# A change to a kernel

A Trainium2 kernel in raw Bass. Each change is traced through the code before it is run; then its result is given, and at the end why.

## The inputs

From the reference program:

~~~python
D_MODEL = 1024
BATCH = 1
SEQ = 512
DEPTH = 1
HEAD_DIM = 64
LRU_WIDTH = D_MODEL // 2
LRU_BLOCKS = 8
LRU_BLOCK_DIM = LRU_WIDTH // LRU_BLOCKS
CONV_WIDTH = 4
LRU_C = 8.0
NSA_HEADS = D_MODEL // 128
NSA_KV_HEADS = 2
NSA_GROUP = NSA_HEADS // NSA_KV_HEADS
NSA_WIDTH = NSA_HEADS * HEAD_DIM
NSA_KV_WIDTH = NSA_KV_HEADS * HEAD_DIM
CMP_LEN = 32
CMP_STRIDE = 16
SLC_LEN = 64
N_SELECT = 16
WINDOW = 512
SLC_Q_CHUNK = 32
FOX_HEADS = D_MODEL // 128
FOX_WIDTH = FOX_HEADS * HEAD_DIM
Q_BLOCK = 128
D_MIX = LRU_WIDTH + NSA_WIDTH + FOX_WIDTH
IN_SPLITS = (LRU_WIDTH, LRU_WIDTH,
             NSA_WIDTH, NSA_KV_WIDTH, NSA_KV_WIDTH, NSA_KV_WIDTH, NSA_KV_WIDTH, NSA_KV_WIDTH, NSA_KV_WIDTH,
             3 * NSA_HEADS, NSA_WIDTH,
             FOX_WIDTH, FOX_WIDTH, FOX_WIDTH, FOX_HEADS, FOX_WIDTH)
D_IN = sum(IN_SPLITS)
IN_OFFSETS = tuple(int(o) for o in np.cumsum(IN_SPLITS)[:-1])
NORM_EPS = 1e-6
NEG_INF = -1e30
FORCE_SCORE = 1e9
def setup_inputs(seed: int = 0) -> dict:
    key = jax.random.key(seed)
    ks = jax.random.split(key, 22)
    f32 = jnp.float32
    def nrm(k, shape, scale):
        return jax.random.normal(k, shape, f32) * scale
    L = DEPTH
    a0 = jax.random.uniform(ks[10], (L, LRU_WIDTH), f32, 0.9, 0.999)
    return {
        'x': nrm(ks[0], (BATCH, SEQ, D_MODEL), 1.0),
        'norm_g': 1.0 + nrm(ks[1], (L, D_MODEL), 0.1),
        'w_in': nrm(ks[2], (L, D_MODEL, D_IN), D_MODEL ** -0.5),
        'w_out': nrm(ks[3], (L, D_MIX, D_MODEL), D_MIX ** -0.5),
        'conv_w': nrm(ks[4], (L, CONV_WIDTH, LRU_WIDTH), CONV_WIDTH ** -0.5),
        'conv_b': nrm(ks[5], (L, LRU_WIDTH), 0.02),
        'lru_wa': nrm(ks[6], (L, LRU_BLOCKS, LRU_BLOCK_DIM, LRU_BLOCK_DIM), LRU_BLOCK_DIM ** -0.5),
        'lru_ba': nrm(ks[7], (L, LRU_WIDTH), 0.1),
        'lru_wx': nrm(ks[8], (L, LRU_BLOCKS, LRU_BLOCK_DIM, LRU_BLOCK_DIM), LRU_BLOCK_DIM ** -0.5),
        'lru_bx': nrm(ks[9], (L, LRU_WIDTH), 0.1),
        'lru_lambda': jnp.log(a0) - jnp.log1p(-a0),
        'nsa_q_g': 1.0 + nrm(ks[11], (L, HEAD_DIM), 0.1),
        'nsa_k_g': 1.0 + nrm(ks[12], (L, 3, HEAD_DIM), 0.1),
        'cmp_pe_k': nrm(ks[13], (L, CMP_LEN, HEAD_DIM), 0.1),
        'cmp_pe_v': nrm(ks[14], (L, CMP_LEN, HEAD_DIM), 0.1),
        'cmp_wk': nrm(ks[15], (L, CMP_LEN, HEAD_DIM, HEAD_DIM), (CMP_LEN * HEAD_DIM) ** -0.5),
        'cmp_wv': nrm(ks[16], (L, CMP_LEN, HEAD_DIM, HEAD_DIM), (CMP_LEN * HEAD_DIM) ** -0.5),
        'nsa_gate_b': nrm(ks[17], (L, 3 * NSA_HEADS), 0.1),
        'fox_q_g': 1.0 + nrm(ks[18], (L, HEAD_DIM), 0.1),
        'fox_k_g': 1.0 + nrm(ks[19], (L, HEAD_DIM), 0.1),
        'fox_f_b': 2.0 + nrm(ks[20], (L, FOX_HEADS), 0.5),
    }
def setup_inputs(seed=0):
    import zlib
    import numpy as np
    out = dict(_drawn_inputs(seed))
    spreads = {}
    factors = {'conv_b': 3.551,
     'lru_ba': 8.0,
     'lru_bx': 8.0,
     'nsa_q_g': 8.0,
     'nsa_k_g': 8.0,
     'cmp_pe_k': 8.0,
     'cmp_pe_v': 3.499,
     'nsa_gate_b': 8.0,
     'fox_q_g': 5.491,
     'fox_k_g': 5.369}
    for name, (base, spread) in spreads.items():
        noise = np.random.default_rng([zlib.crc32(name.encode()), seed]).standard_normal(out[name].shape)
        drawn = base * np.exp(spread * noise) if base else spread * noise
        out[name] = jnp.asarray(drawn.astype(out[name].dtype))
    for name, factor in factors.items():
        out[name] = (out[name] * factor).astype(out[name].dtype)
    return out
~~~

## The kernel

This version passes the check below. Parts that the changes do not touch are left out, as marked.

~~~python
from contextlib import ExitStack
import numpy as np
import concourse.bass as bass
from concourse import mybir
F32 = mybir.dt.float32
F32R = mybir.dt.float32r
BF16 = mybir.dt.bfloat16
ACT = mybir.ActivationFunctionType
ALU = mybir.AluOpType
AX = mybir.AxisListType
P = 128
SEQ, D = 512, 1024
HD = 64
KT = D // P
NT = SEQ // P
LRU_T = 512 // P
# ... lines 17 to 27 left out
CHUNKS = ([("u", j) for j in range(4)] + [("kc", 0), ("vc", 0), ("ks", 0), ("kw", 0)]
          + [("nq", j) for j in range(4)] + [("vn", j) for j in range(3)] + [("zl", j) for j in range(4)]
          + [("fq", j) for j in range(4)] + [("fk", 0), ("vf", 0), ("vf", 1)] + [("fk", j) for j in range(1, 4)]
          + [("vf", 2), ("vf", 3)] + [("zn", j) for j in range(4)] + [("zf", j) for j in range(4)])
N_IN = len(CHUNKS)
N_STREAM = N_IN + ET
AT = {x: c for c, x in enumerate(CHUNKS)}
NSA_NORMED = 6
NORMED = [c for c, (kind, _) in enumerate(CHUNKS) if kind in ("ks", "kw", "nq", "fq", "fk")]
TOKEN_MAJOR = {"vn": 3, "vf": 2}
FG_W = HEADS + 3 * HEADS
VN_W = 2 * KVH * HD + FG_W
VN_P = VN_W // TOKEN_MAJOR["vn"]
NSA_END = AT["zl", 3] + 1
# ... lines 42 to 47 left out
S_RING, P_RING, M_RING, R_RING = 4, 6, 8, 4
KEYS = 3 * P
PT_W = (NT - 1) * KEYS + NT * P
MIDDLE = 3
COLS = {"u": 0, "zl": 512, "nq": 1024, "kc": 1536, "vc": 1664, "ks": 1792, "vs": 1920, "kw": 2048, "vw": 2176,
        "gl": 2304, "zn": 2328, "fq": 2840, "fk": 3352, "vf": 3864, "fl": 4376, "zf": 4384}
CH = {}
_at = 0
for _n, _w in (("norm_g", KT), ("conv_w", CONV * LRU_T), ("conv_b", LRU_T), ("ba", LRU_T), ("bx", 2 * LRU_T),
               ("lam", LRU_T), ("nq_g", 1), ("fq_g", 1), ("ks_g", 1), ("kw_g", 1), ("fk_g", 1), ("kcmp_g", 1),
               ("fg_b", FG_W), ("pe_k", CMP_LEN // 2), ("pe_v", CMP_LEN // 2)):
    CH[_n] = _at
    _at += _w
# ... lines 61 to 68 stand in the diff
POOL_SQUARES, ACT_SQUARES, VECTOR_SQUARES = (0, 1), (2, 3, 4, 5), (6, 7)
X_PARTS = KT // 2
QUARTER = P // NT
WARM_UP = 12
GATES_AT = {("u", 2): 0, ("u", 3): 1, ("kc", 0): 3}
GAIN = {"ks": "ks_g", "kw": "kw_g", "nq": "nq_g", "fq": "fq_g", "fk": "fk_g"}
def program(nc, xT, x_tok, w_in, w_out, chan, const, lru_w, cmp_w, out):
    ctx = ExitStack()
    with ctx:
        def sem(name):
            return ctx.enter_context(nc.semaphore(name))
        def sb(name, shape, dt=F32, where=ctx):
            return where.enter_context(nc.sbuf_tensor(name, shape, dt))
# ... lines 82 to 94 left out
        y_lru = sb("y_lru", [P, LRU_T, SEQ])
# ... lines 96 to 101 left out
        eps1, eps64, one1, half_eps = small[:, 0:1], small[:, 1:2], small[:, 2:3], small[:, 3:5]
        csp = sb("csp", [P, 2, LRU_T])
# ... lines 104 to 116 left out
        v_blocks = sb("v_blocks", [P, KVH, GROUP * HD])
        cmp_stat = sb("cmp_stat", [P, 3, HEADS])
        with ExitStack() as v:
            xh = sb("xh", [P, KT, SEQ], F32R, v)
            xl = sb("xl", [P, KT, SEQ], F32R, v)
            with ExitStack() as m:
                q_nsa = sb("q_nsa", [P, HEADS, SEQ], F32R, m)
                k_nsa = sb("k_nsa", [P, 2 * KVH, 2, SEQ], F32R, m)
                cmp_w_sb = sb("cmp_w_sb", [P, 2, CMP_STRIDE // 2, 2 * HD], F32, m)
                kv_pair = sb("kv_pair", [P, 2, KVH + 1, SEQ], F32, m)
                with ExitStack() as w:
# ... lines 128 to 136 stand in the diff
                    k_cmp_w = sb("k_cmp_w", [HD, KVH, CMP_PAD], F32, w)
                    cmp_late = sb("cmp_late", [HD, KVH + 1, CMP_PAD], F32, w)
                    lru_w_sb = sb("lru_w_sb", [P, 2, LRU_T, HD], F32, w)
                    kv_cm = sb("kv_cm", [P, 2, SEQ], F32, w)
                with ExitStack() as w:
                    v_fox = sb("v_fox", [P, NT, HEADS * HD], F32, w)
                    o_fox = sb("o_fox", [P, HEADS // 2, SEQ], F32, w)
                    probs = sb("probs", [P, P_RING - 2, SEQ], F32, w)
                    with ExitStack() as p:
                        parts_fox = sb("parts_fox", [P, 4, SEQ], F32R, p)
                    pT = sb("pT", [P, 2, 2, PT_W], F32, w)
# ... lines 148 to 169 left out
        wh_ready, wl_ready, w_used = sem("wh_ready"), sem("wl_ready"), sem("w_used")
        xh_ready, xl_ready, x_sq = sem("xh_ready"), sem("xl_ready"), sem("x_sq")
        x_sq_pool, x_sq_act, sel_set, zeros_ready = sem("x_sq_pool"), sem("x_sq_act"), sem("sel_set"), sem("zeros_ready")
        x_sum, rms_seed, rms_ready = sem("x_sum"), sem("rms_seed"), sem("rms_ready")
        rstd_spread, rcol_ready, rstd_ready = sem("rstd_spread"), sem("rcol_ready"), sem("rstd_ready")
        small_consts = sem("small_consts")
        proj_done, proj_read = sem("proj_done"), sem("proj_read")
        pad_ready = sem("pad_ready")
        conv_first, conv_done = sem("conv_first"), sem("conv_done")
        lru_gates, lru_sig, lru_tau = sem("lru_gates"), sem("lru_sig"), sem("lru_tau")
        lam_act, csp_ready = sem("lam_act"), sem("csp_ready")
# ... lines 181 to 186 stand in the diff
        kv_shifted = [sem("kv_shifted_k"), sem("kv_shifted_v")]
        pe_placed, cmp_prod, cmp_moved = sem("pe_placed"), sem("cmp_prod"), sem("cmp_moved")
        cmp_evac, cmp_sq, cmp_mean, cmp_std = sem("cmp_evac"), sem("cmp_sq"), sem("cmp_mean"), sem("cmp_std")
        k_cmp_n, k_cmp_hr, k_cmp_ready = sem("k_cmp_n"), sem("k_cmp_hr"), sem("k_cmp_ready")
        v_cmp_T, v_cmp_ready = sem("v_cmp_T"), sem("v_cmp_ready")
        sq_ready, sq_high, sq_low = sem("sq_ready"), sem("sq_high"), sem("sq_low")
        norm_mean, norm_seed = sem("norm_mean"), sem("norm_seed")
        c_placed, zeros_placed = [sem(f"c_placed{i}") for i in range(HEADS // 2)], sem("zeros_placed")
        q_placed, fox_consts = [sem(f"q_placed{i}") for i in range(HEADS // 2)], sem("fox_consts")
        normed, h_ready, l_ready, stacked = sem("normed"), sem("h_ready"), sem("l_ready"), sem("stacked")
        cmp_s, cmp_shift, cmp_exp, cmp_p = sem("cmp_s"), sem("cmp_shift"), sem("cmp_exp"), sem("cmp_p")
# ... lines 198 to 207 left out
            def link(ins):
                n[0] += 1
                ins.then_inc(s, 1)
                eng().wait_ge(s, n[0])
# ... lines 212 to 214 left out
        def width(c):
            return KT * VN_P if c < N_IN and CHUNKS[c][0] == "vn" else D
        def proj_bank(unit):
            first = max(proj_units(c) for c in (0, NSA_END, FOX_END) if proj_units(c) <= unit)
# ... lines 219 to 225 left out
            return NORMED.index(c)
        def stack_copies(c):
            return 4 * c
        def norm_parts(c):
            return parts_nsa if nth_normed(c) < NSA_NORMED else parts_fox
        tile_sel = o_nsa[:, 0, :].rearrange("p (t q) -> p t q", t=NT)
        rms, rms_sq, rms_w = (work[:, i * P:(i + 1) * P] for i in range(3))
        def x_square(k):
            return o_nsa[:, k + 1, :] if k < NT - 1 else y_lru[:, k - (NT - 1), :] if k < KT - 1 else sq[:, :]
        def wait_x(eng, k):
# ... lines 236 to 241 stand in the diff
            return slice((1 - s) * HD, (1 - s) * HD + 3)
        def query_and_ones(h):
            if h // 2 in Q_SLOT:
                return wl[:, Q_SLOT[h // 2] % HL, h % 2 * SEQ:(h % 2 + 1) * SEQ]
            return q_first[:, h % 2, :]
        def wait_slot(eng, c):
            k = c - HL
            if k >= N_IN:
                eng.wait_ge(w_used, k - N_IN + 1)
            elif k >= 0:
# ... lines 252 to 282 left out
        def split_outputs(e):
            order = [x for i in range(4, 8) for x in older_outputs(i) + ((LRU_T + i - 1,) if i > 4 else ())]
            return (order + [LRU_T + 7]).index(e) + 1
        def z_raw(i):
            return qr[:, i % 2, :] if i < 4 else probs[:, i - 4, :]
# ... lines 288 to 291 left out
        def output_tile(e):
            if e < LRU_T:
                return lambda y: y[:, e, :], y_lru[:, e, :]
            i = e - LRU_T
# ... lines 296 to 307 left out
        def probs_of(u, a, b):
            slot = u % P_RING
            spare = {P_RING - 2: work, P_RING - 1: std}
            return spare[slot][:, a:b] if slot in spare else probs[:, slot, a:b]
# ... lines 312 to 323 left out
        def _(sp):
# ... lines 325 to 331 left out
            def stack(c):
                kind, j = CHUNKS[c]
# ... lines 334 to 337 left out
                for s in range(2):
                    own, other = half_of(s), half_of(1 - s)
                    if kind in ("nq", "fq"):
                        q = (q_nsa if kind == "nq" else q_fox)[:, 2 * j + s, :]
                        copies = ((q[own, :], parts[own, 2, :]), (q[other, :], parts[own, 3, :]))
                    elif kind == "fk":
                        k = k_fox[:, 2 * j + s, :, :]
                        copies = ((k[own, :, :], parts[own, 2:4, :]), (k[other, 0, :], parts[own, 2, :]))
                    else:
                        k = k_nsa[:, s + (KVH if kind == "kw" else 0), :, :]
# ... lines 348 to 350 left out
            def place_queries(i):
                if i == 0:
                    sp.wait_ge(stacked, 16 * stack_copies(nth_normed(AT["fq", 1]) + 1))
# ... lines 354 to 400 left out
            for c in range(4, N_STREAM + 6):
# ... lines 402 to 413 left out
                if k == AT["fq", 2]:
# ... lines 415 to 417 left out
                if k == AT["vf", 3]:
# ... lines 419 to 429 left out
        def _(pool):
# ... lines 431 to 435 left out
            nc.gpsimd.memset(one1, 1.0).then_inc(small_consts, 1)
            nc.gpsimd.memset(ones, 1.0).then_inc(ones_ready, 1)
            nc.gpsimd.memset(mask_row[:, 0:SEQ - P], 0.0)
            for k in POOL_SQUARES:
                wait_x(pool, k)
                nc.gpsimd.tensor_tensor(x_square(k), x_raw[:, k, :], x_raw[:, k, :], ALU.mult).then_inc(x_sq_pool, 1)
# ... lines 442 to 457 left out
            for j in range(LRU_T):
                nc.gpsimd.memset(u_pad[j][:, 0:CONV - 1], 0.0).then_inc(pad_ready, 1)
            def scale_probs(first, last):
                for u in range(first, last):
# ... lines 462 to 465 left out
                    gate = gates[:, t, HEADS + 3 * h + b:HEADS + 3 * h + b + 1] if group == "nsa" else one1
                    nc.gpsimd.tensor_scalar(p, p, rcp[:, q % R_RING, u % 2:u % 2 + 1], gate,
                                            ALU.mult, ALU.mult).then_inc(p_scaled, 1)
# ... lines 469 to 472 left out
        def _(act):
            link = chain(lambda: act, "act_chain")
            def split_ahead(c):
                if c + AHEAD != AT["vn", 2]:
# ... lines 477 to 485 left out
            def rsqrt_seed(x, scale, y, y2, w, rows=P):
                big = scale != 1.0
                link(act.activation(y, x, ACT.Ln, bias=(eps64 if big else eps1)[0:rows, :], scale=scale))
                link(act.activation(y, y, ACT.Exp, scale=-0.5))
                act.activation(y2, y, ACT.Square)
                return act.activation(w, x, ACT.Identity, bias=half_eps[0:rows, int(big):int(big) + 1],
                                      scale=-0.5 * scale)
            def before(c):
                kind, j = CHUNKS[c]
                if kind == "u":
                    act.wait_ge(proj_read, proj_units(c) + 1)
                    if j == 0:
                        act.wait_ge(pad_ready, LRU_T)
                    act.activation(xc[j][:, :], u_pad[j][:, 0:SEQ], ACT.Identity, bias=ch("conv_b", j),
                                   scale=ch("conv_w", j)).then_inc(conv_first, 1)
# ... lines 501 to 508 left out
            def zl_sigmoid(j):
# ... lines 510 to 512 left out
                act.activation(zl_gated(j), y_lru[:, j, :], ACT.Sigmoid).then_inc(zl_sig, 1)
            def lru_sigmoids(j):
# ... lines 515 to 517 left out
                    act.activation(tau[j][:, :], gate_banks(j)[0][:, :], ACT.Sigmoid, bias=ch("ba", j)).then_inc(lru_sig, 1)
                    for b in range(2):
                        own, other = half_of(b), half_of(1 - b)
                        act.activation(ig[j][own, :], gate_banks(j)[1][other, :], ACT.Sigmoid,
                                       bias=ch("bx", 2 * j + b)[other]).then_inc(lru_sig, 1)
                    act.wait_ge(lru_sig, 3 * j + 3)
                    act.activation(tau[j][:, :], tau[j][:, :], ACT.Tanh,
                                   scale=csp[:, 0, j:j + 1]).then_inc(lru_tau, 1)
            def norm_seeds(c):
                kind = CHUNKS[c][0]
                if c in NORMED:
                    n = nth_normed(c)
                    act.wait_ge(norm_mean, n + 1)
                    eighth = kind in ("nq", "fq")
                    if n >= 1:
                        act.wait_ge(normed, n)
                    link(act.activation(std[:, :], norm_bank(n), ACT.Ln, bias=eps64 if eighth else eps1,
                                        scale=64.0 if eighth else 1.0))
                    link(act.activation(std[:, :], std[:, :], ACT.Exp, scale=-0.5))
                    act.activation(work[:, :], std[:, :], ACT.Square).then_inc(norm_seed, 1)
            def norm_high(c):
                kind, j = CHUNKS[c]
                if c in NORMED:
                    n = nth_normed(c)
                    act.wait_ge(normed, n + 1)
                    if n >= 1:
                        act.wait_ge(stacked, 16 * stack_copies(n))
                    act.activation(norm_parts(c)[:, 2, :], qr[:, n % 2, :], ACT.Copy).then_inc(h_ready, 1)
            def lru_roots(js):
# ... lines 547 to 559 stand in the diff
                    act.wait_ge(cmp_evac, 1)
                act.activation(cmp_late[:, :, :], half_windows(i)[HD:P], ACT.Copy).then_inc(cmp_moved, 1)
            def read_tokens(c, first, last):
                kind, j = CHUNKS[c]
                if kind not in TOKEN_MAJOR or j % TOKEN_MAJOR[kind]:
                    return
# ... lines 566 to 572 stand in the diff
                    act.wait_ge(proj_done, unit + 1)
                    dst = v_nsa[:, t, :] if kind == "vn" else v_fox[:, t, j * P:(j + 2) * P]
                    act.activation(dst, proj_bank(unit)[:, 0:VN_W if kind == "vn" else 2 * P], ACT.Copy,
                                   scale=rstd_col[:, t:t + 1]).then_inc(proj_read, 1)
            def gate_exps():
                act.wait_ge(fg_sum, 1)
                act.activation(gates[:, :, HEADS:], fg[:, :, HEADS:], ACT.Exp, scale=-1.0).then_inc(fg_act, 1)
                act.activation(gates[:, :, 0:HEADS], fg[:, :, 0:HEADS], ACT.Abs).then_inc(fg_act, 1)
                act.wait_ge(fg_act, 2)
                link(act.activation(gates[:, :, 0:HEADS], gates[:, :, 0:HEADS], ACT.Exp, scale=-1.0))
                act.activation(gates[:, :, 0:HEADS], gates[:, :, 0:HEADS], ACT.Ln, bias=one1).then_inc(fg_act, 1)
            def zeros_and_ones():
# ... lines 585 to 589 left out
                for h in range(2):
                    act.wait_ge(fox_consts, h + 1)
                    rows = const_rows(h)
                    act.activation(query_and_ones(h)[rows, :], one1[rows, :].broadcast_to([3, SEQ]),
# ... lines 594 to 606 left out
            def z_gate(c):
                i = c - FIRST_Z
                act.wait_ge(proj_read, proj_units(c) + 1)
                if i == 0:
                    act.wait_ge(zl_done, LRU_T)
# ... lines 612 to 616 left out
            def older_high(i):
                for e in older_outputs(i):
                    dst, src = output_tile(e)
                    if e >= LRU_T:
                        act.wait_ge(y_ready, e - LRU_T + 1)
                    act.activation(dst(yh), src, ACT.Copy).then_inc(yh_ready, 1)
            def fox_high(i):
                act.wait_ge(y_ready, i + 1)
                act.activation(yh[:, LRU_T + i, :], z_raw(i), ACT.Copy).then_inc(yh_ready, 1)
            def unit_exp(u):
# ... lines 627 to 635 left out
                act.activation(probs_of(u, 0, n), SCORE[u % S_RING][:, 0:n], ACT.Exp, scale=-1.0,
                               bias=negmax[:, u % M_RING:u % M_RING + 1],
# ... lines 638 to 654 left out
            def high_x(k):
                wait_x(act, k)
                act.activation(xh[:, k, :], x_raw[:, k, :], ACT.Copy, scale=ch("norm_g", k)).then_inc(xh_ready, 1)
# ... lines 658 to 666 left out
            lam = chn[:, CH["lam"]:CH["lam"] + LRU_T]
            link(act.activation(csp[:, 1, :], lam, ACT.Abs))
            link(act.activation(csp[:, 1, :], csp[:, 1, :], ACT.Exp, scale=-1.0))
            act.activation(csp[:, 1, :], csp[:, 1, :], ACT.Ln, bias=one1).then_inc(lam_act, 1)
            act.wait_ge(x_sum, 1)
            link(act.activation(rms, MEAN[:, 0:P], ACT.Ln, bias=eps1, scale=1.0 / D))
            link(act.activation(rms, rms, ACT.Exp, scale=-0.5))
            act.activation(rms_sq, rms, ACT.Square)
            act.activation(rms_w, MEAN[:, 0:P], ACT.Identity, bias=half_eps[:, 0:1],
                           scale=-0.5 / D).then_inc(rms_seed, 1)
            for c in range(NSA_END):
                if c in (AT["vn", 1], AT["vn", 2]):
                    continue
                if CHUNKS[c][0] == "zl":
# ... lines 681 to 686 left out
                    act.activation(p, p, ACT.Exp).then_inc(cmp_exp, 1)
# ... lines 688 to 691 left out
                if c == AT["nq", 0]:
                    cmp_move(0)
                if c == AT["nq", 2]:
                    cmp_move(1)
                if c == AT["vn", 0]:
# ... lines 697 to 712 left out
                if c == AT["ks", 0]:
# ... lines 714 to 726 left out
                if c + AHEAD == AT["vn", 1]:
                    split(AT["vn", 2])
                if c == AT["kc", 0]:
                    lru_sigmoids(2)
                if c == AT["vc", 0]:
                    lru_sigmoids(3)
                    lru_roots(range(LRU_T - 1))
# ... lines 734 to 736 left out
                if c == AT["nq", 0]:
                    act.wait_ge(cmp_evac, 1)
                    act.activation(k_cmp_sq[:, :, :], k_cmp[:, :, :], ACT.Square).then_inc(cmp_sq, 1)
                if c == AT["nq", 2]:
# ... lines 741 to 744 left out
            for c in range(NSA_END, FOX_END):
# ... lines 746 to 752 left out
                if c == AT["vf", 0]:
                    lru_roots((LRU_T - 1,))
                    lru_inverses((LRU_T - 1,))
                if c == AT["fk", 1]:
# ... lines 757 to 759 left out
                if c == AT["vf", 3]:
                    zl_sigmoid(LRU_T - 1)
# ... lines 762 to 778 left out
        def _(dve):
# ... lines 780 to 782 left out
            def evac(c):
                kind, j = CHUNKS[c]
# ... lines 785 to 788 left out
                if kind == "u":
                    dst = u_pad[j][:, CONV - 1:]
                elif kind == "zl":
                    dst = y_lru[:, j, :]
                elif kind in ("kc", "vc"):
                    dst = kv_cm[:, 0 if kind == "kc" else 1, :]
                elif kind in ("zn", "zf"):
# ... lines 796 to 808 left out
                dve.tensor_tensor(dst, proj_bank(unit)[:, :], rstd_bc[:, :], ALU.mult).then_inc(proj_read, 1)
            def before(c):
                kind, j = CHUNKS[c]
                if kind in TOKEN_MAJOR:
                    return
                evac(c)
                if kind == "u":
                    for k in range(1, CONV):
                        if k == 1:
                            dve.wait_ge(conv_first, j + 1)
                        ins = dve.scalar_tensor_tensor(xc[j][:, :], u_pad[j][:, k:k + SEQ],
                                                       ch("conv_w", k * LRU_T + j), xc[j][:, :], ALU.mult, ALU.add)
# ... lines 821 to 823 left out
                            ins.then_inc(conv_done, 1)
            def split_low(c):
                if c >= N_STREAM:
                    return
                dve.wait_ge(wh_ready, c + 1)
                cols = slice(0, width(c))
                dve.tensor_tensor(wl[:, c % HL, cols], raw[:, c % RAW, cols], wh[:, c % HL, cols].bitcast(F32),
                                  ALU.subtract).then_inc(wl_ready, 1)
            def zl_gate(j):
                dve.wait_ge(zl_sig, j + 1)
                dve.tensor_tensor(y_lru[:, j, :], y_lru[:, j, :], zl_gated(j), ALU.mult).then_inc(zl_done, 1)
# ... lines 835 to 841 stand in the diff
                    dve.wait_ge(norm_seed, n + 1)
                    scale = 64.0 if CHUNKS[c][0] in ("nq", "fq") else 1.0
                    link(dve.scalar_tensor_tensor(work[:, :], norm_bank(n), EPS, work[:, :], ALU.add, ALU.mult))
                    link(dve.scalar_tensor_tensor(std[:, :], work[:, :], -3.0 / scale, std[:, :], ALU.add, ALU.mult))
            def norm(c):
                if c in NORMED:
                    n = nth_normed(c)
                    dve.scalar_tensor_tensor(qr[:, n % 2, :], qr[:, n % 2, :], ch(GAIN[CHUNKS[c][0]]), std[:, :],
                                             ALU.mult, ALU.mult).then_inc(normed, 1)
            def low_parts(c):
                if c in NORMED:
# ... lines 853 to 855 left out
                    dve.tensor_tensor(parts[:, 3, :], qr[:, n % 2, :], parts[:, 2, :].bitcast(F32),
                                      ALU.subtract).then_inc(l_ready, 1)
            def square_low(c):
                if c in NORMED:
                    parts = norm_parts(c)
                    dve.wait_ge(sq_high, nth_normed(c) + 1)
                    dve.tensor_tensor(parts[:, 1, :], sq[:, :], parts[:, 0, :].bitcast(F32),
                                      ALU.subtract).then_inc(sq_low, 1)
            def gate_sums():
                dve.wait_ge(proj_read, proj_units(AT["vn", 2]))
                bias = chn[:, CH["fg_b"]:CH["fg_b"] + FG_W].unsqueeze(1).broadcast_to([P, NT, FG_W])
                dve.tensor_tensor(fg[:, :, :], fg, bias, ALU.add).then_inc(fg_sum, 1)
            def branch_gates():
                dve.wait_ge(fg_act, 1)
                link(dve.tensor_scalar(gates[:, :, HEADS:], gates[:, :, HEADS:], 1.0, None, ALU.add))
                dve.reciprocal(gates[:, :, HEADS:], gates[:, :, HEADS:]).then_inc(gates_ready, 1)
                dve.wait_ge(gates_ready, 1)
            def log_sigmoid():
# ... lines 874 to 876 left out
                dve.tensor_tensor(gates[:, :, 0:HEADS], f, gates[:, :, 0:HEADS], ALU.subtract).then_inc(log_ready, 1)
            def forget_gates():
# ... lines 879 to 882 left out
                link(dve.memset(one, 1.0))
                link(dve.tensor_tensor_scan(b, one, log_f, 0.0, ALU.mult, ALU.subtract))
                link(dve.tensor_copy(c_rows[0:HEADS, :], b))
                link(dve.tensor_tensor(b, b, c_rows[0:HEADS, :].bitcast(F32), ALU.subtract))
                link(dve.tensor_copy(mid, b))
                link(dve.tensor_tensor(b, b, mid.bitcast(F32), ALU.subtract))
                dve.tensor_copy(c_rows[32:32 + HEADS, :], mid.bitcast(F32))
                dve.tensor_copy(c_rows[64:64 + HEADS, :], b).then_inc(c_ready, 1)
            def gate_input(j):
                dve.wait_ge(lru_sig, 3 * j + 3)
                dve.tensor_tensor(ig[j][:, :], ig[j][:, :], xc[j][:, :], ALU.mult).then_inc(lru_ix, 1)
# ... lines 894 to 902 stand in the diff
                    link(dve.scalar_tensor_tensor(h, t, 1.0, d, ALU.add, ALU.mult))
# ... lines 904 to 910 stand in the diff
                for j, part in TAIL_AT.get(c, ()):
                    lru_tail(j, part)
            def cmp_out(i):
                dve.wait_ge(cmp_moved, i + 1)
                dve.wait_ge(small_consts, 2)
                early, late, pe_sum = half_windows(i)[0:HD], cmp_late[:, :, :], cmp_late[:, KVH, 0:1]
                link(dve.tensor_tensor(pe_sum, early[:, KVH, 0:1], late[:, KVH, 1:2], ALU.add))
                dve.scalar_tensor_tensor((k_cmp if i == 0 else v_cmp)[:, :, 0:N_CMP], early[:, 0:KVH, 0:N_CMP], pe_sum,
                                         late[:, 0:KVH, 1:N_CMP + 1], ALU.add, ALU.add).then_inc(cmp_evac, 1)
            def v_cmp_blocks():
                dve.wait_ge(v_cmp_T, 1)
                for r in range(GROUP):
                    dve.tensor_copy(v_blocks[32 * r:32 * r + 32, :, r * HD:(r + 1) * HD],
# ... lines 924 to 931 left out
            def cmp_norm():
                dve.wait_ge(cmp_std, 1)
                kc, ks, ky, kw = (x[:, :, :].rearrange("p g n -> p (g n)") for x in (k_cmp, k_cmp_sq, k_cmp_y, k_cmp_w))
                link(dve.tensor_tensor(ks, ks, kw, ALU.mult))
                link(dve.scalar_tensor_tensor(ky, ks, 1.5, ky, ALU.add, ALU.mult))
                dve.scalar_tensor_tensor(kc, kc, ch("kcmp_g")[0:HD], ky, ALU.mult, ALU.mult).then_inc(k_cmp_n, 1)
            def cmp_low():
                dve.wait_ge(k_cmp_hr, 2)
                for half in (slice(0, HD), slice(HD, P)):
                    dve.tensor_tensor(k_cmp_l[half], k_cmp[:, :, :], k_cmp_h[0:HD].bitcast(F32),
                                      ALU.subtract).then_inc(k_cmp_ready, 1)
            def cmp_probs(t):
# ... lines 944 to 952 left out
                link(dve.tensor_tensor(p3, s4[:, :, 1, :], mask.unsqueeze(1).broadcast_to([P, HEADS, CMP_PAD]),
                                       ALU.add))
                link(dve.tensor_tensor(p3, p3, s4[:, :, 0, :], ALU.add))
                link(dve.tensor_reduce(mx, p3, AX.X, ALU.max))
                dve.tensor_tensor(p3, p3, mx.unsqueeze(2).broadcast_to([P, HEADS, CMP_PAD]),
                                  ALU.subtract).then_inc(cmp_shift, 1)
                if t == 0:
                    split_low(AT["zl", 1])
                    branch_gates()
                    v_cmp_blocks()
                if t == 1:
                    cmp_transposed(0)
# ... lines 965 to 971 stand in the diff
                link(dve.tensor_tensor(rc, rc, gates[:, t, HEADS::3], ALU.mult))
                dve.tensor_tensor(p3, p3, rc.unsqueeze(2).broadcast_to([P, HEADS, CMP_PAD]),
                                  ALU.mult).then_inc(cmp_p, 1)
            def gated_chunk(t):
                cmp_probs(t)
                if t == 2:
                    split_low(AT["zl", 3])
                if t == 3:
                    zl_gate(2)
                evac(AT["zl", t])
# ... lines 982 to 985 left out
                if t == 2:
                    split_low(NSA_END)
            def z_times_o(c):
# ... lines 989 to 992 left out
                link(dve.tensor_tensor(z, z, z_gated(i), ALU.mult))
                if i < 4:
                    dve.tensor_tensor(o_nsa[:, i, :], z, o_nsa[:, i, :], ALU.mult).then_inc(y_ready, 1)
                else:
                    dve.tensor_tensor(z, z, o_fox[:, i - 4, :], ALU.mult).then_inc(y_ready, 1)
            def older_low(i):
                for e in older_outputs(i):
                    dst, src = output_tile(e)
                    dve.wait_ge(yh_ready, split_outputs(e))
                    dve.tensor_tensor(dst(yl), src, dst(yh).bitcast(F32), ALU.subtract).then_inc(yl_ready, 1)
            def fox_low(i):
                dve.wait_ge(yh_ready, split_outputs(LRU_T + i))
                dve.tensor_tensor(yl[:, LRU_T + i, :], z_raw(i), yh[:, LRU_T + i, :].bitcast(F32),
                                  ALU.subtract).then_inc(yl_ready, 1)
            def finish_pair(w):
# ... lines 1008 to 1012 left out
                if group == "nsa":
                    if i == 0:
                        dve.wait_ge(cmp_o_read, NT)
                    dve.tensor_tensor(o_nsa[:, i, :], o, o_nsa[:, i, :], ALU.add).then_inc(pair_done, 1)
                else:
                    dve.tensor_copy(o_fox[:, i, :], o).then_inc(pair_done, 1)
            def attention(first, last):
                for s, inside in steps(first, last):
                    if inside(s) is not None:
# ... lines 1022 to 1026 left out
                        dve.tensor_tensor_reduce(scores, scores, mask_row[:, SEQ - n:], scale=-1.0, scalar=3.0e38,
                                                 op0=ALU.add, op1=ALU.min,
# ... lines 1029 to 1038 left out
                        wait_pT_buffer(dve, u)
                        dve.tensor_copy(pT_of(u), PT[u % PTB][:, 0:n]).then_inc(pT_dve, 1)
                    u = inside(s - 1)
                    if u is not None and u % 2:
                        q = u // 2
                        dve.wait_ge(p_ready, u + 1)
                        if q >= R_RING:
                            dve.wait_ge(p_scaled, 2 * (q - R_RING) + 2)
                        dve.reciprocal(rcp[:, q % R_RING, :], rsum[:, q % R_RING, :]).then_inc(rcp_ready, 1)
                    if first == 0 and s == last + T_LAG:
                        split_low(NSA_END + 1)
# ... lines 1050 to 1056 stand in the diff
            def low_x(k):
                dve.wait_ge(xh_ready, k + 1)
                dve.scalar_tensor_tensor(xl[:, k, :], x_raw[:, k, :], ch("norm_g", k), xh[:, k, :].bitcast(F32),
                                         ALU.mult, ALU.subtract).then_inc(xl_ready, 1)
            dve.wait_ge(chan_loaded, 16)
            low_x(0)
            low_x(1)
            split_low(0)
            for k in range(2, KT):
                wait_x(dve, k)
                low_x(k)
            split_low(1)
            for k in VECTOR_SQUARES:
                dve.tensor_tensor(x_square(k), x_raw[:, k, :], x_raw[:, k, :], ALU.mult).then_inc(x_sq, 1)
            split_low(2)
            dve.wait_ge(lam_act, 1)
            lam = chn[:, CH["lam"]:CH["lam"] + LRU_T]
            link(dve.tensor_scalar(csp[:, 0, :], lam, -1.0, 0.0, ALU.mult, ALU.max))
            link(dve.tensor_tensor(csp[:, 0, :], csp[:, 0, :], csp[:, 1, :], ALU.add))
            dve.tensor_scalar(csp[:, 0, :], csp[:, 0, :], 4.0, None, ALU.mult).then_inc(csp_ready, 1)
            for first, n, scale in (("nq_g", 2, 64.0), ("ks_g", 3, 1.0)):
                g = chn[:, CH[first]:CH[first] + n]
                link(dve.tensor_scalar(g, g, -0.5 * scale, None, ALU.mult))
            dve.wait_ge(rms_seed, 1)
            link(dve.tensor_tensor(rms_w, rms_sq, rms_w, ALU.mult))
            dve.scalar_tensor_tensor(rms, rms_w, 1.5, rms, ALU.add, ALU.mult).then_inc(rms_ready, 1)
# ... lines 1083 to 1089 left out
            for c in range(NSA_END):
# ... lines 1091 to 1094 left out
                if c == AT["nq", 0]:
                    cmp_out(0)
                if c == AT["nq", 2]:
                    cmp_out(1)
                if c == AT["vn", 0]:
# ... lines 1100 to 1104 left out
                    lru_tails(c)
                    gate_sums()
                    continue
                if CHUNKS[c][0] == "vn":
                    continue
                if c == AT["kc", 0]:
                    split_low(c + AHEAD)
                    attention_tables()
                    gate_input(0)
                    gate_input(1)
                    continue
                if c == AT["vc", 0]:
                    split_low(c + AHEAD)
# ... lines 1118 to 1123 stand in the diff
                    norm_root(c - 1)
                square_low(c)
                if c >= 1:
                    norm(c - 1)
                if c + AHEAD != AT["vn", 2]:
                    split_low(c + AHEAD)
                if c >= 1:
                    low_parts(c - 1)
                if c + AHEAD == AT["vn", 1]:
                    split_low(AT["vn", 2])
                if c == AT["nq", 3]:
                    cmp_norm()
                lru_tails(c)
            attention(0, NSA_UNITS)
            for c in range(NSA_END, FOX_END):
# ... lines 1139 to 1157 stand in the diff
                    lru_output(LRU_T - 1)
                if c == FIRST_Z + 1:
                    forget_gates()
                if c == FOX_END - 2:
                    split_low(c + AHEAD)
                if CHUNKS[c][0] == "zn" and c < FOX_END - 2:
                    z_times_o(c)
                if c == NSA_END or CHUNKS[c][0] == "zn" and c < FOX_END - 2:
                    split_low(c + AHEAD)
            attention(NSA_UNITS, UNITS)
            dve.wait_ge(s_ready, UNITS)
# ... lines 1169 to 1181 left out
            for n, t in enumerate(OUT_ORDER):
                for half in range(2):
                    dve.wait_ge(out_sum, 2 * n + half + 1)
                    cols = slice(half * 512, (half + 1) * 512)
                    dve.tensor_tensor(y_out[:, t, cols], bank[2 * t + half][:, :], x_res[:, t, cols],
                                      ALU.add).then_inc(out_ready, 1)
        @block.tensor
        def _(pe):
            def project(c):
                kind, j = CHUNKS[c]
                slot = c % HL
                if kind in TOKEN_MAJOR:
                    n = TOKEN_MAJOR[kind]
                    if j % n:
                        return
                    pe.wait_ge(wl_ready, c + n)
                    hi, lo = (w[:, slot:slot + n, 0:width(c)].rearrange("p s (k c) -> p k s c", k=KT) for w in (wh, wl))
                    for t in range(NT):
                        unit = proj_units(c) + t
                        wait_bank(pe, unit)
                        dst = proj_bank(unit)[:, 0:n * width(c) // KT].rearrange("p (s c) -> p s c", s=n)
                        toks = slice(t * P, (t + 1) * P)
                        for k in range(KT):
                            pe.matmul(dst, xh[:, k, toks], hi[:, k], start=(k == 0), stop=False)
# ... lines 1206 to 1212 stand in the diff
                wait_bank(pe, unit)
                dst = proj_bank(unit)[:, :]
                if c == 0:
                    first_chunk(dst)
                    return
                if c == 1:
                    second_chunk(dst)
                    return
                pe.wait_ge(wl_ready, c + 1)
                for k in range(KT):
                    if k == KT // 2 and c == AT["kc", 0]:
# ... lines 1224 to 1296 left out
            def gates_of(j):
# ... lines 1298 to 1302 left out
                for i in range(2):
                    for b in range(2):
                        own, dst = half_of(b), half_of(b if i == 0 else 1 - b)
                        mm = pe.matmul(gate_banks(j)[i][dst, :], lru_w_sb[own, i, j, :], xc[j][own, :],
# ... lines 1307 to 1349 left out
            def unit_scores(u):
# ... lines 1351 to 1357 left out
                if u in (2, NSA_UNITS + 2):
                    pe.wait_ge(proj_read, proj_units(NSA_END if u == 2 else FOX_END) - 1)
                if u in (3, NSA_UNITS + 3):
                    pe.wait_ge(proj_read, proj_units(NSA_END if u == 3 else FOX_END))
# ... lines 1362 to 1378 left out
            def pair_values(w, tiles):
                group, i, b = pairs[w]
                o = out_of(w)
                if 0 in tiles:
# ... lines 1383 to 1389 left out
                for j in tiles:
# ... lines 1391 to 1396 left out
            def attention(first, last):
                for s, inside in steps(first, last):
                    if s == last + T_LAG:
                        project(NSA_END if last == NSA_UNITS else FOX_END)
# ... lines 1401 to 1412 left out
            for c in range(NSA_END):
# ... lines 1414 to 1416 left out
                if c == AT["kw", 0]:
                    pe.wait_ge(lru_sig, 3 * LRU_T)
                    compress(0)
                if c == AT["nq", 1]:
# ... lines 1421 to 1425 left out
                if c == AT["nq", 3]:
# ... lines 1427 to 1441 left out
            for c in range(NSA_END, FOX_END):
                if c == NSA_END + 2:
                    wait_pT(pe, NSA_UNITS - 1)
                if c > NSA_END:
                    project(c)
                if c == AT["fk", 0]:
# ... lines 1448 to 1482 left out
def pack(x, norm_g, w_in, w_out, conv_w, conv_b, lru_wa, lru_ba, lru_wx, lru_bx, lru_lambda, nsa_q_g, nsa_k_g,
# ... lines 1484 to 1487 left out
    for c, (kind, j) in enumerate(CHUNKS):
        if kind == "vn":
# ... lines 1490 to 1494 left out
        o = COLS[kind] + j * P
# ... lines 1496 to 1501 left out
    put("conv_w", conv_w[0].reshape(CONV * LRU_T, P).T)
    for name, a in (("conv_b", conv_b), ("ba", lru_ba), ("lam", lru_lambda)):
        put(name, a[0].reshape(LRU_T, P).T)
    put("bx", np.tile(lru_bx[0].reshape(2 * LRU_T, HD).T, (2, 1)))
# ... lines 1506 to 1511 left out
    lru = np.stack([a[0].reshape(LRU_T, 2, HD, HD).transpose(1, 2, 0, 3).reshape(P, LRU_T, HD)
# ... lines 1513 to 1534 left out
def kernel(**inputs):
# ... lines 1536 to 1539 left out
    for name, a in pack(**{k: np.asarray(v) for k, v in inputs.items()}).items():
        a = np.ascontiguousarray(a)
        arrays[f"in_{name}"] = a
        args.append(nc.dram_tensor(f"in_{name}", a.shape, mybir.dt.from_np(a.dtype), kind="ExternalInput").ap())
    y = nc.dram_tensor("out_y", (SEQ, D), F32, kind="ExternalOutput").ap()
# ... lines 1545 to 1547 left out
~~~

## The check

Each version is built for the chip and then run in the instruction-level simulator with its race detector on. The run must end, and the outputs must be finite and agree with the reference within bounds. A version can fail by a data race, a semaphore race, a deadlock, NaN or inf, wrong values, a read of memory that it has not written, or a refusal by the build. The simulator fills memory that was never written with NaN and refuses most reads of bytes that still belong to an earlier tile. The race detector takes semaphore waits and drains, with what follows from them, as order. Queue order serves between TensorE's matmuls and transposes, except in the row-tile case below; on another engine it does not order a compute instruction's write after an earlier compute instruction's read, whatever the distance. It also counts as data races, when nothing orders them, two engines on one PSUM bank and 32-partition quadrant, reads included; two matmuls from different row tiles of one tiling mode into one bank and quadrant; and two Pool instructions in which different Q7 cores both read or both write the same 16 partitions, the cores being counted from each operand's start partition. A wait on an engine's compute instruction covers its earlier compute instructions. Most reads of SBUF or PSUM bytes last written under another tensor's name are refused, padding included.

## Change 1, to the kernel above

~~~diff
--- before.py
+++ after.py
@@ -61,8 +61,8 @@
 CH_W = _at
 IDENT, BLOCK, CAUSAL, CMPMASK, CONST_W = 0, P, 2 * P, 3 * P, 3 * P + NT * CMP_PAD
 FIRST_Z = AT["zn", 0]
-TAIL_AT = {AT["ks", 0]: ((0, 0), (0, 1), (0, 2)), AT["kw", 0]: ((1, 0),), AT["nq", 0]: ((1, 1),), AT["nq", 1]: ((1, 2),),
-           AT["vf", 2]: ((3, 0), (3, 1), (3, 2))}
+TAIL_AT = {AT["ks", 0]: ((0, 0), (0, 1)), AT["vn", 0]: ((0, 2),), AT["fq", 0]: ((1, 2), (2, 0)), AT["fq", 1]: ((2, 1),),
+           AT["vf", 0]: ((2, 2),), AT["vf", 2]: ((3, 0), (3, 1), (3, 2))}
 OUT_ORDER = (2, 1, 0, 3)
 Q_SLOT = {1: N_IN - 2, 2: N_IN - 1}
 STACK_LAG = 6
@@ -128,9 +128,11 @@
                     x_raw = sb("x_raw", [P, KT, SEQ], F32, w)
                 with ExitStack() as w:
                     u_pad, xc, tau, ig = ([None] * LRU_T for _ in range(4))
-                    for j in (2, 3, 0, 1):
-                        for name, tiles in (("xc", xc), ("tau", tau), ("ig", ig)):
-                            tiles[j] = sb(f"{name}{j}", [P, SEQ], F32, w)
+                    for name, tiles, j in (("xc", xc, 1), ("tau", tau, 1), ("ig", ig, 1), ("tau", tau, 2), ("xc", xc, 2),
+                                           ("ig", ig, 2), ("tau", tau, 3), ("ig", ig, 3), ("xc", xc, 3), ("xc", xc, 0),
+                                           ("tau", tau, 0), ("ig", ig, 0)):
+                        tiles[j] = sb(f"{name}{j}", [P, SEQ], F32, w)
+                    for j in range(LRU_T):
                         u_pad[j] = sb(f"u_pad{j}", [P, SEQ + CONV - 1], F32, w)
                     k_cmp_sq = sb("k_cmp_sq", [HD, KVH, CMP_PAD], F32, w)
                     k_cmp_y = sb("k_cmp_y", [HD, KVH, CMP_PAD], F32, w)
@@ -181,6 +183,7 @@
         zl_sig, zl_done = sem("zl_sig"), sem("zl_done")
         ones_ready = sem("ones_ready")
         lru_sqrt, lru_seed = sem("lru_sqrt"), sem("lru_seed")
+        lru_decay = sem("lru_decay")
         lru_ix, lru_ixs, lru_h, lru_out = sem("lru_ix"), sem("lru_ixs"), sem("lru_h"), sem("lru_out")
         fg_sum, fg_act, gates_ready = sem("fg_sum"), sem("fg_act"), sem("gates_ready")
         log_ready, log_T, log_placed, c_ready = sem("log_ready"), sem("log_T"), sem("log_placed"), sem("c_ready")
@@ -236,6 +239,12 @@
             eng.wait_ge(x_loaded[k * X_PARTS // KT], 16)
         def gate_banks(j):
             return (MEAN, NORM_W) if j % 2 else (AUX_A, AUX_B)
+        def lru_root(j):
+            return probs[:, j, :] if j == LRU_T - 1 else u_pad[j][:, 0:SEQ]
+        def lru_inverse(j):
+            return probs[:, 0, :] if j == LRU_T - 1 else xc[j][:, :]
+        def lru_state(j):
+            return probs[:, j, :] if j > 0 else u_pad[j][:, 0:SEQ]
         def half_of(s):
             return slice(s * HD, (s + 1) * HD)
         def const_rows(s):
@@ -547,13 +556,14 @@
                 act.wait_ge(lru_tau, max(js) + 1)
                 act.wait_ge(conv_done, max(js) + 1)
                 for j in js:
-                    act.activation(u_pad[j][:, 0:SEQ], tau[j][:, :], ACT.Sqrt, scale=4.0).then_inc(lru_sqrt, 1)
+                    act.activation(lru_root(j), tau[j][:, :], ACT.Sqrt, scale=4.0).then_inc(lru_sqrt, 1)
                 act.preload_act_table_set("natural_log_exp_and_others")
             def lru_inverses(js):
                 for j in js:
                     act.wait_ge(lru_ix, j + 1)
-                    link(act.activation(xc[j][:, :], tau[j][:, :], ACT.Ln, bias=one1))
-                    act.activation(xc[j][:, :], xc[j][:, :], ACT.Exp, scale=-1.0).then_inc(lru_seed, 1)
+                    d = lru_inverse(j)
+                    link(act.activation(d, tau[j][:, :], ACT.Ln, bias=one1))
+                    act.activation(d, d, ACT.Exp, scale=-1.0).then_inc(lru_seed, 1)
             def cmp_move(i):
                 act.wait_ge(cmp_prod, i + 1)
                 if i == 1:
@@ -566,7 +576,7 @@
                 for t in range(first, last):
                     unit = proj_units(c) + t
                     if t == 0 and kind == "vf" and j == 0:
-                        act.wait_ge(lru_out, LRU_T - 1)
+                        act.wait_ge(lru_decay, LRU_T - 1)
                     if t == 0:
                         act.wait_ge(proj_read, unit)
                         act.wait_ge(rcol_ready, 1)
@@ -835,7 +845,7 @@
             def lru_output(j):
                 dve.wait_ge(zl_done, j + 1)
                 dve.wait_ge(lru_h, j + 1)
-                dve.tensor_tensor(y_lru[:, j, :], y_lru[:, j, :], u_pad[j][:, 0:SEQ], ALU.mult).then_inc(lru_out, 1)
+                dve.tensor_tensor(y_lru[:, j, :], y_lru[:, j, :], lru_state(j), ALU.mult).then_inc(lru_out, 1)
             def norm_root(c):
                 if c in NORMED:
                     n = nth_normed(c)
@@ -894,9 +904,9 @@
             def scale_input(j):
                 dve.wait_ge(lru_ix, j + 1)
                 dve.wait_ge(lru_sqrt, j + 1)
-                dve.tensor_tensor(ig[j][:, :], ig[j][:, :], u_pad[j][:, 0:SEQ], ALU.mult).then_inc(lru_ixs, 1)
+                dve.tensor_tensor(ig[j][:, :], ig[j][:, :], lru_root(j), ALU.mult).then_inc(lru_ixs, 1)
             def lru_tail(j, part):
-                t, h, g, d = tau[j][:, :], u_pad[j][:, 0:SEQ], ig[j][:, :], xc[j][:, :]
+                t, h, g, d = tau[j][:, :], lru_state(j), ig[j][:, :], lru_inverse(j)
                 if part == 0:
                     dve.wait_ge(lru_seed, j + 1)
                     dve.wait_ge(lru_ixs, j + 1)
@@ -904,7 +914,8 @@
                     link(dve.scalar_tensor_tensor(d, h, 2.0, d, ALU.subtract, ALU.mult))
                 elif part == 1:
                     link(dve.scalar_tensor_tensor(t, t, 1.0, d, ALU.subtract, ALU.mult))
-                    link(dve.scalar_tensor_tensor(g, g, -1.0, d, ALU.mult, ALU.mult))
+                    dve.scalar_tensor_tensor(g, g, -1.0, d, ALU.mult, ALU.mult).then_inc(lru_decay, 1)
+                    dve.wait_ge(lru_decay, j + 1)
                 else:
                     dve.tensor_tensor_scan(h, t, g, 0.0, ALU.mult, ALU.add).then_inc(lru_h, 1)
             def lru_tails(c):
@@ -965,7 +976,8 @@
                     split_low(AT["zl", 2])
                 if t >= 2:
                     zl_gate(t - 2)
-                    lru_output(t - 2)
+                if t == 2:
+                    lru_output(0)
                 dve.wait_ge(cmp_exp, t + 1)
                 link(dve.tensor_reduce(sm, p3, AX.X, ALU.add))
                 link(dve.reciprocal(rc, sm))
@@ -1050,7 +1062,8 @@
                     if s == last + T_LAG:
                         split_low((NSA_END if first == 0 else FOX_END) - 1 + AHEAD)
                     if first == 0 and s == last + T_LAG:
-                        lru_tail(2, 0)
+                        lru_tail(1, 0)
+                        lru_tail(1, 1)
                     v = values_step(first, last, s - 1)
                     if v is not None and NT - 1 in v[1]:
                         finish_pair(v[0])
@@ -1118,6 +1131,7 @@
                     gate_input(2)
                     for j in range(LRU_T - 1):
                         scale_input(j)
+                    gate_input(LRU_T - 1)
                     lru_tails(c)
                     continue
                 if c >= 1:
@@ -1139,19 +1153,18 @@
                 before(c)
                 norm_root(c - 1)
                 if c == NSA_END:
-                    lru_tail(2, 1)
-                    lru_tail(2, 2)
+                    lru_tails(c)
                 square_low(c)
                 norm(c - 1)
                 if NSA_END < c < FOX_END - 2 and CHUNKS[c][0] != "zn":
                     split_low(c + AHEAD)
                 low_parts(c - 1)
-                if c == AT["fk", 0]:
-                    gate_input(LRU_T - 1)
                 if c == AT["vf", 1]:
                     scale_input(LRU_T - 1)
-                lru_tails(c)
-                if c == AT["fq", 2]:
+                if c > NSA_END:
+                    lru_tails(c)
+                if c == AT["vf", 1]:
+                    lru_output(1)
                     lru_output(2)
                 if c == AT["vf", 3]:
                     zl_gate(LRU_T - 1)
@@ -1206,7 +1219,7 @@
                             pe.matmul(dst, xh[:, k, toks], lo[:, k], start=False, stop=False)
                             mm = pe.matmul(dst, xl[:, k, toks], hi[:, k], start=False, stop=(k == KT - 1))
                         mm.then_inc(proj_done, 1)
-                        if t == 0:
+                        if t == 1:
                             head_mean(c - 1)
                     return
                 unit = proj_units(c)
~~~

### Trace

1. Hunks in order.
 - `TAIL_AT`: parts move. Old: (0,0..2) at ks0, (1,0) at kw0, (1,1) at nq0, (1,2) at nq1. New: (0,0),(0,1) at ks0; (0,2) at vn0; (1,2),(2,0) at fq0; (2,1) at fq1; (2,2) at vf0; (3,*) at vf2.
 - SBUF order in the second `w` block: xc1, tau1, ig1, tau2, xc2, ig2, tau3, ig3, xc3, xc0, tau0, ig0, then u_pad0..3.
 - New semaphore `lru_decay`.
 - `lru_root`, `lru_inverse`, `lru_state` place some data in `probs`.
 - ACT: `lru_roots` and `lru_inverses` use them.
 - `read_tokens` for vf0 waits on `lru_decay` instead of `lru_out`.
 - DVE: `lru_output`, `scale_input` and `lru_tail` use the helpers; part 1 increments `lru_decay`.
 - `cmp_probs`: only `lru_output(0)` remains.
 - Attention tail: (1,0) and (1,1).
 - `gate_input(3)` moves to vc0.
 - Fox loop: `lru_tails(c)` at fq0 before `square_low`; outputs 1 and 2 at vf1.
 - PE: `head_mean(c - 1)` after t == 1.

2. Overlay arithmetic. The second and third `w` blocks start at one base. A [P, SEQ] F32 tile is 2048 bytes per partition. Second block: xc1 0, tau1 2048, ig1 4096, tau2 6144, xc2 8192, ig2 10240, tau3 12288, ig3 14336, xc3 16384, xc0 18432, tau0 20480, ig0 22528, u_pad0 24576. Third block: `v_fox` [P, 4, 512] is 0..8192, `o_fox` 8192..16384, `probs` (4 slots) 16384..24576, and `parts_fox` and `pT` start at 24576. So `v_fox[:, 0..3, :]` lies on xc1, tau1, ig1, tau2, and `probs` slots 0..3 lie on xc3, xc0, tau0, ig0. The sum of the twelve tiles and four pads is 32816 bytes as before, so space is unchanged.

3. Does NSA attention destroy LRU data still needed through `probs`? xc3 is read last by `gate_input(LRU_T - 1)`, now at vc0. xc0 is read last by tail (0,1) at ks0. tau0 and ig0 are read last by scan (0,2) at vn0. All are on DVE before `attention(0, NSA_UNITS)`, whose row maxima feed `ACT.Exp` through `bias=negmax[...]`. No live data is lost.

4. u_pad under `pT`. u_pad1 and u_pad2 hold roots, read by `scale_input` in the vc0 loop over `range(LRU_T - 1)`. Tail part 0 does not need the root: it first writes h with `scalar_tensor_tensor(h, t, 1.0, d, ALU.add, ALU.mult)`, then reads h. u_pad0 holds state 0, read by `lru_output(0)` at t == 2, after `zl_gate(t - 2)` raised `zl_done` to 1. This closes before attention.

5. Does tail (1,0), which writes `probs[:, 1, :]` at `s == last + T_LAG`, race with PE transposes of an NSA unit in slot 1? The DVE branch that copies PT into pT stands earlier in the step, and a wait there on a later transpose would cover the earlier one. Lines 1029 to 1038 and the unit constants are left out, so this place cannot be decided from the print. It is a possible fault only.

6. Slot 3 for root 3. ACT writes `lru_root(3)` = `probs[:, 3, :]` at vf0. ACT has by then waited on `norm_mean` for the fq chunks, whose PE instructions follow the NSA transposes. `lru_inverse(3)` = `probs[:, 0, :]` has the same cover. `scale_input(3)` reads the root at vf1, before tail (3,0) at vf2 overwrites it as h. Names agree: ACT writes both as `probs`, and DVE reads both as `probs`.

7. `lru_decay` count. Part 1 runs for j = 0, 1, 2, 3, giving 1, 2, 3, 4, each followed by `dve.wait_ge(lru_decay, j + 1)`. The old link after g is thus replaced by an equal wait. In part 2, t and g are complete when the scan reads them. `LRU_T - 1` = 3 is reached by tail (2,1) at fq1.

8. `act.wait_ge(lru_decay, LRU_T - 1)` now guards the writes to `v_fox`. It covers everything on DVE up to the g product of (2,1). Which reads of 0..8192 come after that? xc1: its last use is (1,1), covered. tau1 and ig1: scan (1,2) at fq0, covered as an earlier DVE instruction. tau2, at 6144..8192: scan (2,2) reads it with `dve.tensor_tensor_scan(h, t, g, 0.0, ...)`, t being `tau[2]`. `TAIL_AT` puts that scan at `AT["vf", 0]`, after the counter reached 3.

9. The conflicting write: for kind vf, j = 0, t = 3, `dst = v_fox[:, 3, 0:256]`, bytes 6144..7168, which is tau2[:, 0:256]. It is an ACT activation after `act.wait_ge(proj_done, unit + 1)`. The old wait `lru_out >= 3` came after scan 2 and covered it.

10. Is some other edge ordering scan (2,2) before that write? In the DVE iteration vf0 the order is `norm_root(fk0)`, `square_low`, `norm(fk0)`, `split_low`, `low_parts(fk0)`, then `lru_tails(vf0)`. ACT's waits on `normed` cover only up to `norm(fk0)`, before the scan. The scan itself increments `lru_h`, waited on only in DVE's `lru_output` in the printed lines.

11. Does PE pass an edge along? Unit 3 of vf0 needs `wl_ready >= c + 2` and a free bank. The wait for `wl_ready` stands before the t loop and asks for vf0's and vf1's low parts, which lookahead supplied. The bank wait follows `proj_read`. The token units are read by ACT itself, and the next DVE evacuation is fk1's, because vf1 returns in `before`. Putting `head_mean(fk0)` after t == 1 makes DVE's fk0 chain start after unit 1, which moves the scan later and adds no edge from the scan to ACT.

12. Could ACT read t = 3 late enough? Its call lines (746 to 752) are left out. The t = 3 read increments `proj_read` and must precede fk1's evacuation for the shared count to hold. Up to that evacuation, DVE's increments after the scan are `wl_ready` from later splits, `lru_ixs` and `lru_out`, and no printed ACT line waits on these. `lru_roots((3,))` waits on `lru_tau` and `conv_done`; `lru_inverses((3,))` on `lru_ix >= 4`, already met since vc0. None helps.

13. Consequence: ACT's write of `v_fox[:, 3, 0:256]` and DVE's read of tau2 are unordered. The engines run independently and synchronise only through semaphores, as the Trainium skill's architecture overview states. If ACT came first, the scan would also meet bytes last written as `v_fox`.

14. Remaining places. xc2, ig2, tau3 and ig3 lie under `o_fox`, written only by fox `finish_pair` in the second attention, after (3,2) at vf2. States 1 and 2 in probs 1 and 2 are consumed at vf1, before fox exponentials.

15. Weighing. The tau2 overlay is the firm finding: the weakened wait stops one part short of the last reader. The slot 1 write in step 5 is only possible. The forecast is a data race between ACT's `v_fox` write at t = 3 and DVE's scan (2,2), with an unseen ordering wait in left-out ACT lines the only escape.

Verdict before the run: it fails with a data race (chance of passing: 12 in 100).

### Result

The version failed with a data race.

~~~text
RaceCondition: Single-core race (core 0)
WRITE(v_fox) without proper synchronization with prior op READ(tau2) which is DVE instruction #414, but this WRITE is only synchronized with DVE instructions through #411.
Prior Instruction I-2459 : DVE TensorScalarPtr out=[dt.float32@probs_set+1024:[[2048, 128], [1, 512]]] in=[dt.float32@tau2_set:[[512, 128], [1, 512]], 0, dt.float32@ig2_set:[[512, 128], [1, 512]]] op0=AluOpType.mult reverse0=False op1=AluOpType.add reverse1=False apply_transpose=False is_tensor_scalar_addr=False is_scalar_tensor_tensor=True is_tensor_tensor_scan=True negate_second_output=False  update:S[lru_h]++1
Current Instruction I-1258 : ACT Activation wait:S[proj_done]>=29 out=[dt.float32@v_fox_set+1536:[[2048, 128], [1, 256]]] in=[dt.float32@bank1_set:[[512, 128], [1, 256]], 0, dt.float32@rstd_col_set+3:[[4, 128], [1, 1]], 0] func=ActivationFunctionType.Copy  update:S[proj_read]++1
~~~

## Trying a fix

Steps 8 to 13 found this: the `v_fox+1536` write is t = 3 on `tau2`. Scan (2,2) is #414, while ACT's order reaches #411, likely `norm(fk0)` through `normed`. The scan must precede that norm, and placing it at fk0 needs no new wait that could close a cycle.

~~~diff
--- before.py
+++ after.py
@@ -63,5 +63,5 @@
 FIRST_Z = AT["zn", 0]
 TAIL_AT = {AT["ks", 0]: ((0, 0), (0, 1)), AT["vn", 0]: ((0, 2),), AT["fq", 0]: ((1, 2), (2, 0)), AT["fq", 1]: ((2, 1),),
-           AT["vf", 0]: ((2, 2),), AT["vf", 2]: ((3, 0), (3, 1), (3, 2))}
+           AT["fk", 0]: ((2, 2),), AT["vf", 2]: ((3, 0), (3, 1), (3, 2))}
 OUT_ORDER = (2, 1, 0, 3)
 Q_SLOT = {1: N_IN - 2, 2: N_IN - 1}
~~~

At fk0 the scan stands before the whole vf0 iteration of DVE, so the order that already reached #411 covers its read of `tau2`. Parts (2,0) and (2,1) still come earlier, state 2 is still read at vf1, and no count or space changes. The left-out ACT lines settle which instruction #411 is. A second race in `probs` or under `o_fox` could have been hidden, but the printed waits seem to cover those. Chance of passing: 85 in 100.

The patched version passed the check.

The patch cures the fault: ACT's existing order now covers the scan, with no wait or count added. It gives up only the scan's place at vf0. The try says that left-out ACT lines settle which instruction #411 is; the printed DVE lines do. Counting compute instructions back from the scan at #414 gives `low_parts(fk0)` #413, `split_low` #412 and `norm(fk0)` #411. The ACT wait on `normed` is printed in `norm_high`; only the line that calls it for fk0 is left out. "The scan must precede that norm" says too much: an ACT wait on `lru_h` before t = 3 could also order the pair. The patched version was not run on a chip.

## Why change 1 failed

The deciding rule is in the Trainium skill's architecture overview: engines order only through semaphores. A write over another tensor's bytes must therefore be ordered after their last reader. Before change 1, `act.wait_ge(lru_out, LRU_T - 1)` held ACT until `lru_output(2)`, after scan (2,2).

A chip has the same unordered pair: if ACT comes first, the scan takes V values as decays. Whether the timing on a chip brings ACT there first was not measured.

The trace in hindsight. The forecast was right, and by the right cause; steps 8 to 10 decided it. The bytes of step 2 recount: 12 × 2048 + 4 × 2060 = 32816.

The failing run settles the escape left open in steps 12 and 15: no left-out ACT line supplies the order. Step 5 rested on left-out lines. The patched version keeps that write of `probs` slot 1 and passes, so the checker found it ordered there; that says nothing more about a chip. Step 11's view that the moved `head_mean` adds no edge from the scan to ACT is borne out: the failing run had it at t == 1, and ACT's order still stopped short of the scan. The patched version leaves it there.

To carry over. When a wait that guards overlaid memory is changed to an earlier semaphore, list every tile under each slice of the new tensor and check that its last read or write, including a later scan's read of in-place results, comes before that increment or is ordered before the write by another wait.
